# A change to a kernel

A Trainium2 kernel in raw Bass. Each change is traced through the code before it is run; then its result is given, and at the end why.

## The inputs

From the reference program:

~~~python
D_MODEL = 1024
BATCH = 1
SEQ = 256
DEPTH = 2
CONV_DIM = D_MODEL // 2
CONV_WIDTH = 31
POOL_WINDOWS = (2, 4, 8, 16)
N_POOL_GROUPS = len(POOL_WINDOWS)
POOL_DIM = D_MODEL // 2
POOL_GROUP_DIM = POOL_DIM // N_POOL_GROUPS
POOL_GROUP_OUT = D_MODEL // N_POOL_GROUPS
IN_SPLITS = (CONV_DIM, 2 * CONV_DIM, 2 * CONV_DIM + POOL_DIM, 2 * CONV_DIM + POOL_DIM + D_MODEL)
IN_COLS = 2 * CONV_DIM + POOL_DIM + 2 * D_MODEL
D_FF = 2816
N_EXPERTS = 8
TOP_K = 2
D_FF_EXPERT = 3584
RMS_EPS = 1e-6
LN_EPS = 1e-5
kernel_name = "hybrid_conv_pool_gated_moe_trunk"
_drawn_inputs = setup_inputs
def setup_inputs(seed: int = 0) -> dict:
    key = jax.random.key(seed)
    ks = iter(jax.random.split(key, 32))
    n_dense = (DEPTH + 1) // 2
    n_moe = DEPTH // 2
    f32 = jnp.float32
    def nrm(shape, scale):
        return jax.random.normal(next(ks), shape, f32) * scale
    def gain(shape):
        return 1.0 + 0.02 * jax.random.normal(next(ks), shape, f32)
    return {
        "x": nrm((BATCH, SEQ, D_MODEL), 1.0),
        "mix_norm": gain((DEPTH, D_MODEL)),
        "w_in": nrm((DEPTH, D_MODEL, IN_COLS), D_MODEL ** -0.5),
        "conv_dw": nrm((DEPTH, CONV_WIDTH, CONV_DIM), CONV_WIDTH ** -0.5),
        "conv_dw_b": nrm((DEPTH, CONV_DIM), 0.02),
        "conv_ln_g": gain((DEPTH, CONV_DIM)),
        "conv_ln_b": nrm((DEPTH, CONV_DIM), 0.02),
        "w_conv_out": nrm((DEPTH, CONV_DIM, D_MODEL), CONV_DIM ** -0.5),
        "w_pool": nrm((DEPTH, N_POOL_GROUPS, POOL_GROUP_DIM, POOL_GROUP_OUT), POOL_GROUP_DIM ** -0.5),
        "pool_scale": gain((DEPTH, D_MODEL)),
        "w_out": nrm((DEPTH, D_MODEL, D_MODEL), D_MODEL ** -0.5),
        "ffn_norm": gain((DEPTH, D_MODEL)),
        "dense_w_gate": nrm((n_dense, D_MODEL, D_FF), D_MODEL ** -0.5),
        "dense_w_up": nrm((n_dense, D_MODEL, D_FF), D_MODEL ** -0.5),
        "dense_w_down": nrm((n_dense, D_FF, D_MODEL), D_FF ** -0.5),
        "router_w": nrm((n_moe, D_MODEL, N_EXPERTS), D_MODEL ** -0.5),
        "moe_w_gate": nrm((n_moe, N_EXPERTS, D_MODEL, D_FF_EXPERT), D_MODEL ** -0.5),
        "moe_w_up": nrm((n_moe, N_EXPERTS, D_MODEL, D_FF_EXPERT), D_MODEL ** -0.5),
        "moe_w_down": nrm((n_moe, N_EXPERTS, D_FF_EXPERT, D_MODEL), D_FF_EXPERT ** -0.5),
        "final_norm": gain((D_MODEL,)),
    }
def setup_inputs(seed=0):
    import zlib
    import numpy as np
    out = dict(_drawn_inputs(seed))
    spreads = {}
    factors = {}
    for name, (base, spread) in spreads.items():
        noise = np.random.default_rng([zlib.crc32(name.encode()), seed]).standard_normal(out[name].shape)
        drawn = base * np.exp(spread * noise) if base else spread * noise
        out[name] = __import__('jax').numpy.asarray(drawn.astype(out[name].dtype))
    for name, factor in factors.items():
        out[name] = (out[name] * factor).astype(out[name].dtype)
    return out
~~~

## The kernel

This version passes the check below. Parts that the changes do not touch are left out, as marked.

~~~python
from contextlib import ExitStack
import numpy as np
import concourse.bass as bass
from concourse import mybir
ALU = mybir.AluOpType
ACT = mybir.ActivationFunctionType
AX_X = mybir.AxisListType.X
F32 = mybir.dt.float32
F32R = mybir.dt.float32r
I32 = mybir.dt.int32
P = 128
UNIT = 2048
# ... lines 13 to 15 left out
OVER = 3
# ... lines 17 to 20 left out
        self.per_item, self.n, self.item = per_item, {}, None
    def at(self, sem, n):
        per = self.per_item.get(sem.name, 0)
        return n if self.item is None or not per else self.item * per + n
    def next(self, sem, step=1):
        self.n[sem.name] = self.n.get(sem.name, 0) + step
        return self.at(sem, self.n[sem.name])
def trunk_kernel(nc, x, mix_norm, w_in, conv_dw, conv_dw_b, conv_ln_g, conv_ln_b, w_conv_out, w_pool, pool_scale,
                 w_out, ffn_norm, dense_w_gate, dense_w_up, dense_w_down, router_w, moe_w_gate, moe_w_up,
                 moe_w_down, final_norm, out):
    _, S, D = x.shape
    L = w_in.shape[0]
    TAPS, CD = conv_dw.shape[1:]
    GROUPS, GD, GO = w_pool.shape[1:]
    FD = dense_w_gate.shape[2]
    E, _, FE = moe_w_gate.shape[1:]
    TB = S // P
    KD = D // P
    CC = CD // P
    N = 512
    PAD = TAPS - 1
    WINDOWS = (2, 4, 8, 16)
    REACH = max(WINDOWS)
# ... lines 44 to 64 left out
    FC = FE // N
    DC = FD // N
# ... lines 67 to 86 left out
    def dense_units():
# ... lines 88 to 95 left out
        last = 4 * (DC - 1)
        return units + half + [column_unit(d, last, c) for c in (0, N)] + row_units(d, 4 * DC, 2)
    MIXER = 2 * 7 + 1 + 2 + 4
    STREAM = mixer_units(0) + dense_units() + mixer_units(1)
    U0 = len(STREAM)
    UI = FC * 6
    assert U0 == 2 * MIXER + 33 and U0 % SPLIT == 0 and UI % SPLIT == 0 and UI % RAW == 0
    def item_units(e):
# ... lines 104 to 106 left out
        for c in range(FC):
            units += slab_units(g, c * N) + slab_units(u, c * N)
            if c:
                units += row_units(d, (c - 1) * 4, 4)
# ... lines 111 to 118 stand in the diff
    ring_order = [(U0 + j) % RAW for j in range(RAW)] + list(range(RAW, PLACES))
    seldom = [place for turn, place in enumerate(ring_order) if turn not in (0, 4)]
    rest = [j for j in range(UI) if j not in OFTEN]
    assert len(rest) % len(seldom) == 0
# ... lines 123 to 139 left out
    for slot in range(PLACES):
        PER_ITEM[f"raw_landed{slot}"] = 16 * item_place.count(slot)
    def where(n, in_loop):
# ... lines 143 to 148 stand in the diff
        def sem(name):
            return ctx.enter_context(nc.semaphore(name))
        vecs = sb("vecs", [P, 56])
        small = sb("small", [P, 16])
        items = sb("items", [P, 8], I32)
# ... lines 154 to 157 left out
        xs = sb("xs", [P, TB, D])
        work = sb("work", [P, TB, D])
        hT_hi = sb("hT_hi", [P, KD, S], F32R)
        hT_lo = sb("hT_lo", [P, KD, S], F32R)
        tokA = sb("tokA", [P, TB, N])
        tokP = sb("tokP", [P, TB, N])
# ... lines 164 to 168 left out
        onehot, spreadT = sb("onehot", [P, TB, P], F32R), sb("spreadT", [P, TB, P], F32R)
        y_hi, y_lo = sb("y_hi", [P, D], F32R), sb("y_lo", [P, D], F32R)
# ... lines 171 to 185 left out
        def carve(*shape):
            n = int(np.prod(shape))
            flat = tap_prod[:, :, :].rearrange("p a b -> p (a b)")[:, carved[0]:carved[0] + n]
            carved[0] += n
            names = "abc"[:len(shape)]
            return flat.rearrange(f"p ({' '.join(names)}) -> p {' '.join(names)}", **dict(zip(names, shape)))
        ones = carve(P)
# ... lines 193 to 198 stand in the diff
        expert = carve(E)
        earlier = carve(E, E)
        over = carve(2, E)
        over_sum = carve(E, E)
        over_sel = carve(OVER, E)
        over_idx = carve(OVER, E)
        over_part = carve(OVER, TB, E)
# ... lines 206 to 218 stand in the diff
        act_lo = cT_lo[:, :].rearrange("p (b f t) -> p b f t", b=TB, f=4)
        late_hi = dT_hi[:, :].rearrange("p (b f t) -> p b f t", b=TB, f=4)
        late_lo = dT_lo[:, :].rearrange("p (b f t) -> p b f t", b=TB, f=4)
# ... lines 222 to 225 left out
        bank = [ctx.enter_context(nc.psum_tensor(f"bank{i}", [P, N], F32)) for i in range(8)]
        piece_landed = [sem(f"piece_landed{i}") for i in range(FIRST * PIECES)]
        raw_landed = [sem(f"raw_landed{i}") for i in range(PLACES)]
        hi_ready, lo_ready, unit_used = sem("hi_ready"), sem("lo_ready"), sem("unit_used")
        x_landed = [sem(f"x_landed{h}") for h in range(2)]
        vecs_landed, taps_landed, rw_landed = sem("vecs_landed"), sem("taps_landed"), sem("rw_landed")
        gain_landed, consts_ready, pool_step = sem("gain_landed"), sem("consts_ready"), sem("pool_step")
# ... lines 233 to 241 stand in the diff
        gates_ready, gate_p_scaled = sem("gates_ready"), sem("gate_p_scaled")
        uT_done, uT_ready, conv_step = sem("uT_done"), sem("uT_ready"), sem("conv_step")
        prod_ready, prod_added = sem("prod_ready"), sem("prod_added")
        pooled_done, dT_hi_ready, dT_ready = sem("pooled_done"), sem("dT_hi_ready"), sem("dT_ready")
        mean_done, centred, centred_sq, var_done = sem("mean_done"), sem("centred"), sem("centred_sq"), sem("var_done")
        std_ready, normed, silu_conv = sem("std_ready"), sem("normed"), sem("silu_conv")
        cT_ready = sem("cT_ready")
        yp_merged, yc_gated, merged_ready = sem("yp_merged"), sem("yc_gated"), sem("merged_ready")
        silu_ready, act_ready = sem("silu_ready"), sem("act_ready")
        actT_landed, actT_hi, actT_ready = sem("actT_landed"), sem("actT_hi"), sem("actT_ready")
        y_hi_ready, y_ready = sem("y_hi_ready"), sem("y_ready")
# ... lines 253 to 260 stand in the diff
        class MixerBanks:
            def __init__(self, low, high, x0, x1):
                self.low, self.high, self.x = low, high, x0 + x1
# ... lines 264 to 279 left out
        DENSE = DenseBanks(*MIX0.following())
# ... lines 281 to 293 left out
        def _(sp):
# ... lines 295 to 334 left out
            sp.wait_ge(tables_ready, 1)
            n_items = sp.value_load(items[0:1, 0:1], min_val=E, max_val=E + OVER)
            with sp.If(n_items > E):
                with sp.Fori(E, n_items) as i:
                    seen.item = i
# ... lines 340 to 349 stand in the diff
            steps = [0]
            def step(ins):
                steps[0] += 1
                ins.then_inc(pool_step, 1)
                pool.wait_ge(pool_step, steps[0])
            step(pool.memset(ident[:, :], 0.0))
            step(pool.affine_select(out=ident[:, :], in_=ident[:, :], compare_op=ALU.not_equal, fill=1.0, base=0,
                                    pattern=[[-1, P]], channel_multiplier=1))
# ... lines 358 to 361 left out
            pool.memset(small[:, 12:13], 0.0).then_inc(consts_ready, 1)
# ... lines 363 to 365 left out
            for g, w in enumerate(WINDOWS):
# ... lines 367 to 370 left out
                for band, cols in ((band_0, P + REACH), (band_1, P)):
                    step(pool.affine_select(out=band[:, g, :], in_=band[:, g, :], compare_op=ALU.is_ge, fill=0.0, base=0,
                                            pattern=[[1, cols]], channel_multiplier=-1))
                    step(pool.affine_select(out=band[:, g, :], in_=band[:, g, :], compare_op=ALU.is_ge, fill=0.0,
                                            base=w - 1, pattern=[[-1, cols]], channel_multiplier=1))
                    step(pool.tensor_tensor(band[:, g, 0:P], band[:, g, 0:P], ident[:, :], ALU.subtract))
            pool.memset(small[:, 12:13], 0.0).then_inc(consts_ready, 1)
            inverse_root()
            def router_constants():
                step(pool.memset(ones[:, :], 1.0))
                step(pool.affine_select(out=before[:, :], in_=ones[:, :], compare_op=ALU.is_gt, fill=0.0, base=0,
                                        pattern=[[1, P]], channel_multiplier=-1))
                step(pool.iota(slot_int[:, :], pattern=[[1, P]], base=0, channel_multiplier=0))
                step(pool.tensor_copy(slot_no[:, :], slot_int[:, :]))
                for e in range(E):
                    pool.memset(rev[:, :, e:e + 1], float(E - e))
                    pool.memset(expert[:, e:e + 1], float(e))
# ... lines 388 to 393 stand in the diff
            for l in range(L):
                for c, first, n, before_this in ADDS:
# ... lines 396 to 399 left out
                    pool.tensor_tensor(conv[:, c, :], part, tap_prod[:, (len(PRODUCTS) * l + n) % PRODS, :],
                                       ALU.add).then_inc(prod_added, 1)
                pool.wait_ge(gain_landed, seen.next(gain_landed, 16))
                pool.wait_ge(gates_ready, seen.next(gates_ready, 2 * TB))
                for h in range(2):
                    for b in range(TB):
                        pool.wait_ge(gates_ready, seen.next(gates_ready))
                        part = gate_p[:, b, h * N:(h + 1) * N]
                        pool.tensor_tensor(part, part, row_gain[:, h * N:(h + 1) * N], ALU.mult).then_inc(gate_p_scaled, 1)
                if l == L - 1:
# ... lines 410 to 438 stand in the diff
            unit = [0]
            def split_to(n):
                while unit[0] < n:
                    u = unit[0]
                    slot, landed, _ = where(u, seen.item is not None)
                    act.wait_ge(raw_landed[slot], seen.at(raw_landed[slot], landed))
                    if u >= SPLIT:
                        act.wait_ge(unit_used, seen.at(unit_used, u - SPLIT + 1))
                    width = unit_width(u)
                    act.activation(w_hi[:, u % SPLIT, 0:width], place[slot][:, 0:width], ACT.Copy).then_inc(hi_ready, 1)
                    unit[0] += 1
            def rstd(b):
                return small[:, 6 + b:7 + b]
# ... lines 452 to 454 left out
            def operand_block(k, dst, gain, block_of):
                scale = 1.0 if gain is None else vecs[:, gain + k:gain + k + 1]
# ... lines 457 to 464 left out
            def tap_products(l, n):
                while prods[0] < len(PRODUCTS) * l + n:
                    c, j = PRODUCTS[prods[0] - len(PRODUCTS) * l]
                    if prods[0] >= PRODS:
                        old_l, old = divmod(prods[0] - PRODS, len(PRODUCTS))
                        act.wait_ge(prod_added, len(ADDS) * old_l + PRODUCT_USED[old])
                    tap = taps[:, l, CC * j + c:CC * j + c + 1]
                    bias = vecs[:, V_CB + CC * l + c:V_CB + CC * l + c + 1] if j == 0 else 0.0
                    act.activation(tap_prod[:, prods[0] % PRODS, :], uT[:, c, j:j + S], ACT.Identity, scale=tap,
                                   bias=bias).then_inc(prod_ready, 1)
                    prods[0] += 1
# ... lines 476 to 509 left out
            def mixer(l, U, M):
# ... lines 511 to 514 left out
                def sigmoid_of_b(i, banks):
                    act.wait_ge(unit_used, seen.at(unit_used, U + 2 + 2 * i))
                    for b in range(TB):
                        act.activation(tokA[:, b, i * S:(i + 1) * S], bank[banks[b]][:, S:2 * S], ACT.Sigmoid,
                                       scale=rstd(b)).then_inc(sig_ready, 1)
                def u_columns(i):
                    act.wait_ge(uT_done, seen.next(uT_done))
                    act.activation(uT[:, 2 * i:2 * i + 2, PAD:], bank[M.u[i]][:, :].rearrange("p (c t) -> p c t", c=2),
                                   ACT.Copy).then_inc(uT_ready, 1)
# ... lines 524 to 528 left out
                tap_products(l, 7)
                if l == 0:
# ... lines 531 to 558 stand in the diff
                tap_products(l, 46)
                split_to(U + 15)
# ... lines 561 to 565 left out
                for i in range(2):
                    act.wait_ge(pooled_done, seen.next(pooled_done))
                    act.activation(dT_hi[:, 2 * i * S:2 * (i + 1) * S], bank[M.pooled[i]][:, :], ACT.Copy).then_inc(dT_hi_ready, 1)
                act.wait_ge(var_done, seen.next(var_done))
                act.activation(ln_std[:, :], bank[M.var][:, 0:S], ACT.Sqrt, bias=small[:, 13:14]).then_inc(std_ready, 1)
# ... lines 571 to 616 left out
            for k in (0, 1, 4, 5):
                if k % 2 == 0:
                    act.wait_ge(xT_done, seen.next(xT_done, 1 if k == 0 else 2))
                g = V_FFN + KD + k
                act.activation(hT[:, k, :], bank[R_X[k // 2]][:, (k % 2) * S:(k % 2 + 1) * S], ACT.Copy,
                               scale=vecs[:, g:g + 1]).then_inc(routerT_act, 1)
            act.wait_ge(x_ready, seen.next(x_ready, 2 * TB))
            for b in range(TB):
                sum_of_squares(b)
            act.wait_ge(logitsT_done, 1)
# ... lines 627 to 637 stand in the diff
                        act.wait_ge(tokT_landed, seen.next(tokT_landed))
# ... lines 639 to 652 stand in the diff
            act.wait_ge(diff_ready, seen.next(diff_ready))
# ... lines 654 to 675 stand in the diff
                    act.activation(tokA[:, 0, :], bank[0][:, :], ACT.Silu).then_inc(silu_ready, 1)
                split_to(U0 + UI - 1)
# ... lines 678 to 686 stand in the diff
        def _(dve):
            seen = Seen(PER_ITEM)
            unit = [0]
            steps = [0]
            def step(ins):
                steps[0] += 1
                ins.then_inc(dve_step, 1)
                dve.wait_ge(dve_step, steps[0])
            def split_to(n):
                while unit[0] < n:
                    u = unit[0]
                    dve.wait_ge(hi_ready, seen.at(hi_ready, pieces(u + 1)))
# ... lines 699 to 703 left out
            def rstd(b):
                return small[:, 6 + b:7 + b]
# ... lines 706 to 708 left out
            def operand_block(k, hi, lo, gain, block_of):
                scale = 1.0 if gain is None else vecs[:, gain + k:gain + k + 1]
# ... lines 711 to 901 left out
            def router_operand(k):
                if k % 2 == 0:
                    dve.wait_ge(xT_done, 2 * L * KD // 2 + k // 2 + 1)
                g = V_FFN + KD + k
                dve.tensor_scalar(hT[:, k, :], bank[R_X[k // 2]][:, (k % 2) * S:(k % 2 + 1) * S], vecs[:, g:g + 1], None,
                                  ALU.mult).then_inc(routerT_dve, 1)
            router_operand(2)
            router_operand(3)
            add_to_x(1, MIX1.out, all_of(U0))
            router_operand(6)
# ... lines 912 to 918 stand in the diff
            LG = bank[1][:, 0:TB * E].rearrange("p (b e) -> p b e", b=TB)
            dve.wait_ge(logits_done, seen.next(logits_done))
            def best(values, v, sel):
                step(dve.tensor_reduce(pair[:, v, :], values, AX_X, ALU.max))
                for b in range(TB):
                    ins = dve.scalar_tensor_tensor(route[:, CAND, b, :], values[:, b, :], pair[:, v, b:b + 1], rev[:, b, :],
                                                   ALU.is_equal, ALU.mult)
                step(ins)
                step(dve.tensor_reduce(pair[:, 2, :], r(CAND), AX_X, ALU.max))
                step(dve.tensor_tensor(r(sel), rev[:, :, :], per_e(pair[:, 2, :]), ALU.is_equal))
            best(LG, 0, SEL1)
# ... lines 930 to 941 stand in the diff
            slots, combs = table(slot_of, 1, E), table(comb_of, 1, E)
            dve.wait_ge(rank_done, seen.next(rank_done))
            dve.wait_ge(mask_ready, 1)
            step(dve.scalar_tensor_tensor(r(POS), bank[3][:, 0:TB * E].rearrange("p (b e) -> p b e", b=TB), -NOWHERE,
                                          r(MASK), ALU.add, ALU.mult))
            step(dve.tensor_scalar(slots, r(POS), NOWHERE, None, ALU.add))
            def gather_matrix(column):
# ... lines 949 to 956 stand in the diff
            step(dve.tensor_tensor(over_sum[:, :, :], earlier[:, :, :], over[:, 0, :].unsqueeze(1).to_broadcast([P, E, E]), ALU.mult))
            step(dve.tensor_reduce(over[:, 1, :], over_sum[:, :, :], AX_X, ALU.add))
            step(dve.tensor_reduce(over_val[:, N_OVER, 0:1], over[:, 0, :], AX_X, ALU.add))
            dve.tensor_scalar(items[:, 0:1], over_val[:, N_OVER, 0:1], float(E), None, ALU.add)
            for k in range(OVER):
                ins = dve.scalar_tensor_tensor(over_sel[:, k, :], over[:, 1, :], float(k), over[:, 0, :], ALU.is_equal, ALU.mult)
# ... lines 963 to 968 left out
            def overflow_sums(values):
                for k in range(OVER):
                    ins = dve.tensor_tensor(over_part[:, k, :, :], values, over_sel[:, k, :].unsqueeze(1).to_broadcast([P, TB, E]), ALU.mult)
# ... lines 972 to 983 left out
            def gathered_lo():
                for k in range(KD):
# ... lines 986 to 988 left out
                    dve.scalar_tensor_tensor(tokT_lo[:, k, :], bank[6 + k // 4][:, (k % 4) * P:(k % 4 + 1) * P],
                                             vecs[:, g:g + 1], tokT_hi[:, k, :].bitcast(F32), ALU.mult,
                                             ALU.subtract).then_inc(tokT_ready, 1)
            def rest_of_result():
                for h in range(2):
                    part = slice(h * N, (h + 1) * N)
                    dve.wait_ge(y_hi_ready, seen.next(y_hi_ready))
                    dve.tensor_tensor(y_lo[:, part], bank[4 + h][:, :], y_hi[:, part].bitcast(F32), ALU.subtract).then_inc(y_ready, 1)
            def add_scattered(b, column, banks):
                for h in range(2):
                    dve.wait_ge(scatter_done, seen.next(scatter_done))
                    part = xs[:, b, h * N:(h + 1) * N]
                    dve.scalar_tensor_tensor(part, bank[banks[h]][:, :], comb_of[:, bass.ds(column * TB + b, 1)], part,
                                             ALU.mult, ALU.add).then_inc(scatter_added, 1)
            def item_hidden_lo(slot=0):
                dve.wait_ge(actT_hi, seen.next(actT_hi))
# ... lines 1005 to 1040 stand in the diff
            dve.wait_ge(gain_landed, 16 * (L + 1))
            for b in range(TB):
                dve.wait_ge(sumsq_ready, seen.next(sumsq_ready))
                dve.tensor_scalar(small[:, 2 + b:3 + b], small[:, b:b + 1], 1.0 / D, RMS_EPS, ALU.mult, ALU.add).then_inc(meansq_ready, 1)
            for b in range(TB):
                dve.wait_ge(rstd_ready, seen.next(rstd_ready))
                dve.scalar_tensor_tensor(xs[:, b, :], xs[:, b, :], rstd(b), row_gain[:, :], ALU.mult,
                                         ALU.mult).then_inc(result_ready, 1)
        @block.tensor
        def _(pe):
# ... lines 1051 to 1055 left out
            def slab(U, a_hi, a_lo, banks, fresh=None, amid=None, between=None):
                for j in range(2):
# ... lines 1058 to 1060 left out
                    for b, dst in enumerate(banks):
                        for kk in range(4):
# ... lines 1063 to 1067 left out
                            last = product(dst, a_hi[:, k, b * P:(b + 1) * P], a_lo[:, k, b * P:(b + 1) * P],
# ... lines 1069 to 1075 left out
            def rows(U, units, a_hi, a_lo, dst, start, stop, between=None):
                for j in range(units):
                    pe.wait_ge(lo_ready, seen.at(lo_ready, pieces(U + j + 1)))
                    s = (U + j) % SPLIT
                    for b in range(len(dst)):
                        for kk in range(2):
                            for h in range(2):
                                w = slice(kk * D + h * N, kk * D + (h + 1) * N)
                                last = product(bank[dst[b][h]][:, :], a_hi(2 * j + kk, b), a_lo(2 * j + kk, b),
# ... lines 1085 to 1224 left out
            def last_rows(h):
                s = (U + 32) % SPLIT
                for b in range(TB):
                    for kk in range(2):
                        w = slice(kk * D + h * N, kk * D + (h + 1) * N)
                        last = product(bank[DENSE.out[h][b]][:, :], late_hi[:, b, kk, :], late_lo[:, b, kk, :],
# ... lines 1231 to 1243 left out
            for k in range(KD):
# ... lines 1245 to 1250 left out
                last = nc.tensor.matmul(bank[0][0:E, 0:S], rw[:, k, :], hT[:, k, :], start=k == 0, stop=k == KD - 1)
            last.then_inc(logitsT_done, 1)
            pe.wait_ge(logT_ready, 1)
            for b in range(TB):
                last = nc.tensor.transpose(bank[1][:, b * E:(b + 1) * E], logT[:, b * P:(b + 1) * P], ident[0:E, 0:E])
            last.then_inc(logits_done, 1)
            pe.wait_ge(consts_ready, 3)
            pe.wait_ge(mask_ready, seen.next(mask_ready))
            MASK = 4
            mask = route[:, MASK, :, :]
            nc.tensor.matmul(bank[3][:, 0:TB * E], before[:, :], mask.rearrange("p b e -> p (b e)"), start=True, stop=False)
# ... lines 1262 to 1278 stand in the diff
                    last.then_inc(tokT_landed, 1)
            def spread_transposes():
# ... lines 1281 to 1297 stand in the diff
                for c in range(FC):
                    g = U0 + max(0, 6 * c - 2)
                    if c:
                        pe.wait_ge(silu_ready, seen.at(silu_ready, dense_silu + c))
# ... lines 1302 to 1326 stand in the diff
        "w_out", "ffn_norm", "dense_w_gate", "dense_w_up", "dense_w_down", "router_w", "moe_w_gate", "moe_w_up",
        "moe_w_down", "final_norm"]
_OUTS = [((1, 256, 1024), "float32")]
# ... lines 1330 to 1346 left out
~~~

## The check

Each version is built for the chip and then run in the instruction-level simulator with its race detector on. The run must end, and the outputs must be finite and agree with the reference within bounds. A version can fail by a data race, a semaphore race, a deadlock, NaN or inf, wrong values, a read of memory that it has not written, or a refusal by the build. The simulator fills memory that was never written with NaN and refuses most reads of bytes that still belong to an earlier tile.

## Change 1, to the kernel above

~~~diff
--- before.py
+++ after.py
@@ -111,8 +111,8 @@
         return units + row_units(d, (FC - 1) * 4, 4)
     unit_width = lambda n: UNIT if n >= U0 else STREAM[n][0] * STREAM[n][1]
     PER_ITEM = dict(hi_ready=UI, lo_ready=UI, unit_used=UI, silu_ready=FC, act_ready=FC,
-                    actT_landed=FC, actT_hi=FC, actT_ready=FC, y_hi_ready=2, y_ready=2, onehot_ready=1,
-                    spreadT_landed=1, spreadT_ready=1, scatter_done=4, scatter_added=4, gather_done=2, rows_ready=2,
+                    actT_landed=FC, actT_hi=FC, actT_ready=FC, onehot_ready=1, index_done=1, index_ready=1,
+                    current_ready=1, y_scaled=2, gate_passed=2, item_step=3, scattered=16, rows_landed=16,
                     tokT_landed=2, tokT_hi_ready=KD, tokT_ready=KD)
     PLACES = RAW + 3
     OFTEN = {p: turn for turn, first in ((0, 0), (4, 4)) for p in (first, first + 9, first + 17, first + 25, first + 34)}
@@ -143,6 +143,8 @@
         if not in_loop:
             return place_of[n], landed_at[n], unit_before[n]
         return place_of[n], landed_at[n], unit_before[n + UI] - UI
+    xn_rows = nc.dram_tensor("xn_rows", [S, D], F32).ap()
+    sums = nc.dram_tensor("sums", [S + P, D], F32).ap()
     with ExitStack() as ctx:
         def sb(name, shape, dt=F32):
             return ctx.enter_context(nc.sbuf_tensor(name, shape, dt))
@@ -193,6 +195,7 @@
         before = carve(P)
         slot_no = carve(P)
         slot_int = carve(P).bitcast(I32)
+        row_no = carve(TB)
         logT = carve(S)[0:E, :]
         route = carve(8, TB, E)
         rev = carve(TB, E)
@@ -206,13 +209,18 @@
         over_val = carve(4, OVER)
         over_col = carve(OVER, TB)
         pair = carve(8, TB)
+        token = sb("token", [P, TB, 4], F32R)
+        found = sb("found", [P, 4])
+        next_rows, current_row = sb("next_rows", [P, 2], I32), sb("current_row", [P, 1], I32)
         slot_of = sb("slot_of", [P, TABLE * TB])
         comb_of = sb("comb_of", [P, TABLE * TB])
         vec_rows = work[:, 0, 0:P]
         tap_rows = work[:, 0, P:3 * P].rearrange("p (l c) -> p l c", l=L)
         sq = work[:, 1, :]
+        SLOT_ROW, MINUS_SLOT_ROW, NEXT_SHARE, SHARE = (small[:, i:i + 1] for i in range(8, 12))
+        xn = [t[:, :, :].rearrange("p b n -> p (b n)") for t in (tokA, tokP)]
         junk, tok_rows = gate_c[:, 0, :], gate_p[:, 0, :]
-        xn_hi, xn_lo = (t[:, :, :].rearrange("p (b k) s -> p b (k s)", b=TB) for t in (hT_hi, hT_lo))
+        y_rows = junk
         hT = work[:, :, :].rearrange("p b (k s) -> p (b k) s", s=S)
         ln_std, ln_rstd = sq[:, 0:S], sq[:, S:2 * S]
         act_hi = cT_hi[:, :].rearrange("p (b f t) -> p b f t", b=TB, f=4)
@@ -233,9 +241,10 @@
         vecT_done, vecs_ready = sem("vecT_done"), sem("vecs_ready")
         tapsT_done, taps_ready = sem("tapsT_done"), sem("taps_ready")
         result_ready, out_stored = sem("result_ready"), sem("out_stored")
+        gate_passed, item_step = sem("gate_passed"), sem("item_step")
         sumsq_ready, meansq_ready, rstd_ready = sem("sumsq_ready"), sem("meansq_ready"), sem("rstd_ready")
         first_xT_done = sem("first_xT_done")
-        xn_ready, xT_done, hT_hi_ready, hT_ready = sem("xn_ready"), sem("xT_done"), sem("hT_hi_ready"), sem("hT_ready")
+        xT_done, hT_hi_ready, hT_ready = sem("xT_done"), sem("hT_hi_ready"), sem("hT_ready")
         x_ready, dve_step = sem("x_ready"), sem("dve_step")
         left_done = sem("left_done")
         sig_ready, u_ready, p_ready = sem("sig_ready"), sem("u_ready"), sem("p_ready")
@@ -253,8 +262,10 @@
         routerT_act, routerT_dve, logitsT_done, logT_ready = sem("routerT_act"), sem("routerT_dve"), sem("logitsT_done"), sem("logT_ready")
         logits_done, diff_ready, probs_ready = sem("logits_done"), sem("diff_ready"), sem("probs_ready")
         mask_ready, rank_done, total_done, tables_ready = sem("mask_ready"), sem("rank_done"), sem("total_done"), sem("tables_ready")
-        xn_hi_ready = sem("xn_hi_ready")
-        onehot_ready, gather_done, rows_ready = sem("onehot_ready"), sem("gather_done"), sem("rows_ready")
+        xn_ready, xn_stored, x_stored = sem("xn_ready"), sem("xn_stored"), sem("x_stored")
+        onehot_ready, index_done, index_ready = sem("onehot_ready"), sem("index_done"), sem("index_ready")
+        found_ready, current_ready, y_scaled = sem("found_ready"), sem("current_ready"), sem("y_scaled")
+        scattered, rows_landed, sums_landed = sem("scattered"), sem("rows_landed"), sem("sums_landed")
         tokT_landed, tokT_hi_ready, tokT_ready = sem("tokT_landed"), sem("tokT_hi_ready"), sem("tokT_ready")
         spreadT_landed, spreadT_ready = sem("spreadT_landed"), sem("spreadT_ready")
         scatter_done, scatter_added = sem("scatter_done"), sem("scatter_added")
@@ -340,10 +351,32 @@
                     e = sp.value_load(items[0:1, bass.ds(i - (E - 1), 1)], min_val=0, max_val=E - 1)
                     for j, unit in enumerate(item_units(e)):
                         load(U0 + j, unit)
+            sp.wait_ge(scattered, n_items * 16)
+            for b in range(TB):
+                sp.dma_start(xs[:, b, :], sums[b * P:(b + 1) * P, :]).then_inc(sums_landed, 16)
             for b in range(TB):
                 sp.wait_ge(result_ready, b + 1)
                 sp.dma_start(out[0, b * P:(b + 1) * P, :], xs[:, b, :]).then_inc(out_stored, 16)
             sp.wait_ge(out_stored, 16 * TB)
+        def run_items(eng, seen, unit, item):
+            base = dict(seen.n)
+            item(0)
+            for name, n in seen.n.items():
+                assert n - base.get(name, 0) in (0, PER_ITEM.get(name, 0)), name
+            def loop_body(i):
+                seen.n = dict(base)
+                seen.item, unit[0] = i, U0
+                item(i)
+            with eng.Fori(1, E) as i:
+                loop_body(i)
+            seen.item = None
+            eng.wait_ge(tables_ready, 1)
+            n_items = eng.value_load(items[0:1, 0:1], min_val=E, max_val=E + OVER)
+            with eng.If(n_items > E):
+                with eng.Fori(E, n_items) as i:
+                    loop_body(i)
+            seen.n, seen.item = dict(base), n_items
+            return n_items
         @block.gpsimd
         def _(pool):
             seen = Seen(PER_ITEM)
@@ -388,6 +421,11 @@
                     if e:
                         pool.memset(earlier[:, e, 0:e], 1.0)
                     pool.memset(earlier[:, e, e:E], 0.0)
+                step(pool.iota(slot_int[:, 0:TB], pattern=[[P, TB]], base=0, channel_multiplier=1))
+                step(pool.tensor_copy(row_no[:, :], slot_int[:, 0:TB]))
+                step(pool.tensor_scalar(SLOT_ROW, row_no[:, 0:1], float(S), None, ALU.add))
+                pool.tensor_scalar(MINUS_SLOT_ROW, SLOT_ROW, -1.0, None, ALU.mult)
+                pool.memset(small[:, 14:15], 0.0)
                 pool.memset(slot_of[:, :], NOWHERE)
                 step(pool.memset(comb_of[:, :], 0.0))
                 pool.memset(small[:, 12:13], 0.0).then_inc(consts_ready, 1)
@@ -410,29 +448,31 @@
                     router_constants()
                 for _ in range(2 if l == 0 else 1):
                     inverse_root()
+            def gate_opened():
+                pool.tensor_tensor(small[:, 15:16], small[:, 14:15], small[:, 14:15], ALU.add).then_inc(gate_passed, 1)
+            def fetch_rows():
+                pool.indirect_dma_start(tok_rows, None, xn_rows, bass.IndirectOffsetOnAxis(ap=next_rows[:, 1:2], axis=0),
+                                        bounds_check=S - 1).then_inc(rows_landed, 16)
+            def item(i):
+                pool.wait_ge(gate_passed, seen.at(gate_passed, 1))
+                pool.wait_ge(y_scaled, seen.next(y_scaled, 2))
+                gate_opened()
+                pool.indirect_dma_start(sums, bass.IndirectOffsetOnAxis(ap=current_row[:, 0:1], axis=0), y_rows, None,
+                                        bounds_check=S + P - 1, compute_op=ALU.add).then_inc(scattered, 16)
+                pool.wait_ge(gate_passed, seen.next(gate_passed, 2))
+                pool.wait_ge(index_ready, seen.next(index_ready))
+                gate_opened()
+                fetch_rows()
+            pool.wait_ge(index_ready, seen.next(index_ready))
+            pool.wait_ge(xn_stored, 16 * TB)
+            fetch_rows()
+            pool.wait_ge(x_stored, 16 * TB)
+            gate_opened()
+            run_items(pool, seen, [0], item)
             for b in range(TB):
                 pool.wait_ge(meansq_ready, seen.next(meansq_ready))
                 pool.tensor_tensor(small[:, 6 + b:7 + b], small[:, 2 + b:3 + b], small[:, 4 + b:5 + b],
                                    ALU.pow).then_inc(rstd_ready, 1)
-        def run_items(eng, seen, unit, item):
-            base = dict(seen.n)
-            item(0)
-            for name, n in seen.n.items():
-                assert n - base.get(name, 0) in (0, PER_ITEM.get(name, 0)), name
-            def loop_body(i):
-                seen.n = dict(base)
-                seen.item, unit[0] = i, U0
-                item(i)
-            with eng.Fori(1, E) as i:
-                loop_body(i)
-            seen.item = None
-            eng.wait_ge(tables_ready, 1)
-            n_items = eng.value_load(items[0:1, 0:1], min_val=E, max_val=E + OVER)
-            with eng.If(n_items > E):
-                with eng.Fori(E, n_items) as i:
-                    loop_body(i)
-            seen.n, seen.item = dict(base), n_items
-            return n_items
         @block.scalar
         def _(act):
             seen = Seen(PER_ITEM)
@@ -531,28 +571,28 @@
                     act.dma_start(row_gain[:, :], pool_scale[0:1, :].to_broadcast([P, D])).then_inc(gain_landed, 16)
                     act.dma_start(rw[:, :, :], router_w[0].rearrange("(k p) e -> p k e", p=P)).then_inc(rw_landed, 16)
                 split_to(U + 6)
-                tap_products(l, 8)
+                tap_products(l, 10)
                 sigmoid_of_b(1, M.high)
                 split_to(U + 7)
                 u_columns(1)
-                tap_products(l, 11)
+                tap_products(l, 14)
                 split_to(U + 8)
-                tap_products(l, 15)
+                tap_products(l, 18)
                 gate_half(U + 6, 0, M.low)
                 split_to(U + 9)
-                tap_products(l, 20)
+                tap_products(l, 22)
                 split_to(U + 10)
-                tap_products(l, 24)
+                tap_products(l, 27)
                 gate_half(U + 8, 1, M.high)
                 split_to(U + 11)
-                tap_products(l, 29)
+                tap_products(l, 31)
                 split_to(U + 12)
-                tap_products(l, 33)
+                tap_products(l, 36)
                 gate_half(U + 10, 2, M.low)
                 split_to(U + 13)
-                tap_products(l, 38)
+                tap_products(l, 40)
                 split_to(U + 14)
-                tap_products(l, 42)
+                tap_products(l, 44)
                 act.wait_ge(unit_used, seen.at(unit_used, U + 12))
                 for b in range(TB):
                     act.activation(tokP[:, b, :], bank[M.high[b]][:, :], ACT.Copy, scale=rstd(b)).then_inc(p_ready, 1)
@@ -627,11 +667,12 @@
             act.activation(logT[:, :], bank[0][0:E, 0:S], ACT.Copy).then_inc(logT_ready, 1)
             act.wait_ge(rstd_ready, seen.next(rstd_ready))
             for b in range(TB):
-                act.activation(xn_hi[:, b, :], xs[:, b, :], ACT.Copy, scale=rstd(b)).then_inc(xn_hi_ready, 1)
-            def gathered_rows():
-                for h in range(2):
-                    act.wait_ge(gather_done, seen.next(gather_done))
-                    act.activation(tok_rows[:, h * N:(h + 1) * N], bank[6 + h][:, :], ACT.Copy).then_inc(rows_ready, 1)
+                act.activation(xn[b], xs[:, b, :], ACT.Copy, scale=rstd(b)).then_inc(xn_ready, 1)
+            act.wait_ge(xn_ready, TB)
+            for b in range(TB):
+                act.dma_start(xn_rows[b * P:(b + 1) * P, :], xn[b]).then_inc(xn_stored, 16)
+            for b in range(TB):
+                act.dma_start(sums[b * P:(b + 1) * P, :], xs[:, b, :]).then_inc(x_stored, 16)
             def gathered_hi():
                 for k in range(KD):
                     if k % 4 == 0:
@@ -639,14 +680,13 @@
                     g = V_FFN + KD + k
                     act.activation(tokT_hi[:, k, :], bank[6 + k // 4][:, (k % 4) * P:(k % 4 + 1) * P], ACT.Copy,
                                    scale=vecs[:, g:g + 1]).then_inc(tokT_hi_ready, 1)
-            def result_of_item():
+            def rows_of_item():
                 act.wait_ge(unit_used, seen.at(unit_used, U0))
+                act.wait_ge(current_ready, seen.next(current_ready))
+                if seen.item is not None:
+                    act.wait_ge(scattered, seen.at(scattered, 0))
                 for h in range(2):
-                    act.activation(y_hi[:, h * N:(h + 1) * N], bank[4 + h][:, :], ACT.Copy).then_inc(y_hi_ready, 1)
-            def scatter_matrix():
-                act.wait_ge(spreadT_landed, seen.next(spreadT_landed))
-                act.activation(spreadT[:, :, :], bank[3][:, 0:TB * P].rearrange("p (b t) -> p b t", b=TB),
-                               ACT.Copy).then_inc(spreadT_ready, 1)
+                    act.activation(y_rows[:, h * N:(h + 1) * N], bank[4 + h][:, :], ACT.Copy, scale=SHARE).then_inc(y_scaled, 1)
             def item_hidden_hi(slot=0):
                 act.wait_ge(actT_landed, seen.next(actT_landed))
                 act.activation(act_hi[:, slot, :, :], bank[2][:, :].rearrange("p (f t) -> p f t", f=4), ACT.Copy).then_inc(actT_hi, 1)
@@ -654,22 +694,18 @@
             act.activation(pair[:, 4, :], pair[:, 3, :], ACT.Sigmoid).then_inc(probs_ready, 1)
             act.activation(pair[:, 5, :], pair[:, 3, :], ACT.Sigmoid, scale=-1.0).then_inc(probs_ready, 1)
             split_to(U0 + 3)
-            seen.next(gather_done, 2)
+            act.wait_ge(xn_stored, 16 * TB)
             used_before = TB * (DC + 1)
             def item(i):
                 split_to(U0 + 1)
                 gathered_hi()
                 split_to(U0 + 3)
-                result_of_item()
+                rows_of_item()
                 for c in range(FC):
                     g = U0 + max(0, 6 * c - 2)
                     split_to(g + 4)
                     if c:
                         item_hidden_hi()
-                    if c == 3:
-                        scatter_matrix()
-                    if c == 5:
-                        gathered_rows()
                     split_to(g + 5)
                     act.wait_ge(unit_used, seen.at(unit_used, g + 2))
                     act.wait_ge(act_ready, seen.at(act_ready, used_before + c))
@@ -678,9 +714,12 @@
                 item_hidden_hi(1)
                 split_to(U0 + UI)
             run_items(act, seen, unit, item)
-            result_of_item()
+            act.wait_ge(unit_used, seen.at(unit_used, U0))
+            for h in range(2):
+                act.activation(y_hi[:, h * N:(h + 1) * N], bank[4 + h][:, :], ACT.Copy).then_inc(y_hi_ready, 1)
+            seen.item = None
             for b in range(TB):
-                act.wait_ge(scatter_added, seen.at(scatter_added, 2 * (b + 1)))
+                act.wait_ge(scatter_added, 2 * (b + 1))
                 act.activation(junk, xs[:, b, :], ACT.Square, accum_out=small[:, b:b + 1]).then_inc(sumsq_ready, 1)
                 act.wait_ge(sumsq_ready, seen.next(sumsq_ready))
         @block.vector
@@ -912,7 +951,6 @@
             router_operand(7)
             mean_squares()
             dve.wait_ge(consts_ready, 3)
-            dve.memset(spreadT[:, :, :].bitcast(F32), 0.0)
             per_e = lambda v: v.unsqueeze(2).to_broadcast([P, TB, E])
             CAND, SEL1, LG2, SEL2, MASK, POS, T1, T2 = range(8)
             r = lambda i: route[:, i, :, :]
@@ -930,12 +968,9 @@
             step(dve.scalar_tensor_tensor(r(LG2), r(SEL1), -3.0e38, LG, ALU.mult, ALU.add))
             best(r(LG2), 1, SEL2)
             dve.tensor_tensor(r(MASK), r(SEL1), r(SEL2), ALU.add).then_inc(mask_ready, 1)
-            def xn_rest(b):
-                dve.wait_ge(xn_hi_ready, seen.next(xn_hi_ready))
-                return dve.scalar_tensor_tensor(xn_lo[:, b, :], xs[:, b, :], rstd(b), xn_hi[:, b, :].bitcast(F32), ALU.mult,
-                                                ALU.subtract)
+            dve.tensor_copy(token[:, :, 0], row_no[:, :])
+            dve.tensor_scalar(token[:, :, 1], row_no[:, :], 0.0, 1.0, ALU.mult, ALU.add)
             dve.wait_ge(rstd_ready, seen.next(rstd_ready))
-            xn_rest(0)
             step(dve.tensor_tensor(pair[:, 2, :], pair[:, 0, :], pair[:, 1, :], ALU.subtract))
             dve.tensor_tensor(pair[:, 3, :], pair[:, 2, :], small[:, 6:8], ALU.mult).then_inc(diff_ready, 1)
             table = lambda t, i, n: t[:, i * TB:(i + n) * TB].rearrange("p (i b) -> p b i", b=TB)
@@ -949,8 +984,25 @@
                 for b in range(TB):
                     ins = dve.tensor_scalar(onehot[:, b, :], slot_no[:, :], slot_of[:, bass.ds(column * TB + b, 1)], None, ALU.is_equal)
                 return ins
-            gather_matrix(1)
-            xn_rest(1).then_inc(onehot_ready, 1)
+            gather_matrix(1).then_inc(onehot_ready, 1)
+            def item_step_of(ins):
+                ins.then_inc(item_step, 1)
+                dve.wait_ge(item_step, seen.next(item_step))
+            def shares(column):
+                part = comb_of[:, bass.ds(column * TB, TB)]
+                item_step_of(dve.tensor_copy(token[:, :, 2], part))
+                return dve.tensor_tensor(token[:, :, 3], part, token[:, :, 2].bitcast(F32), ALU.subtract)
+            def slot_rows():
+                dve.tensor_scalar(next_rows[:, 1:2], found[:, 0:1], 0.0, None, ALU.add)
+                item_step_of(dve.scalar_tensor_tensor(found[:, 1:2], found[:, 1:2], MINUS_SLOT_ROW, SLOT_ROW, ALU.mult, ALU.add))
+                dve.tensor_tensor(next_rows[:, 0:1], found[:, 0:1], found[:, 1:2], ALU.add).then_inc(index_ready, 1)
+            def read_found(n):
+                dve.wait_ge(index_done, seen.next(index_done))
+                item_step_of(dve.tensor_copy(found[:, 0:n], bank[3][:, 0:n]))
+            def next_share():
+                dve.tensor_tensor(NEXT_SHARE, found[:, 2:3], found[:, 3:4], ALU.add)
+            read_found(2)
+            slot_rows()
             N_OVER, HAS, SHIFT, INDEX = range(4)
             dve.wait_ge(total_done, 1)
             step(dve.tensor_scalar(over[:, 0, :], bank[2][:, 0:E], float(P), None, ALU.is_gt))
@@ -1005,36 +1057,45 @@
                 dve.tensor_tensor(act_lo[:, slot, :, :], bank[2][:, :].rearrange("p (f t) -> p f t", f=4),
                                   act_hi[:, slot, :, :].bitcast(F32), ALU.subtract).then_inc(actT_ready, 1)
             combination_table()
-            for h in range(2):
-                dve.wait_ge(gather_done, h + 1)
-                dve.tensor_copy(tok_rows[:, h * N:(h + 1) * N], bank[6 + h][:, :]).then_inc(rows_ready, 1)
+            dve.wait_ge(tables_ready, 1)
+            shares(1).then_inc(onehot_ready, 1)
+            dve.tensor_scalar(current_row[:, 0:1], SLOT_ROW, 0.0, None, ALU.add)
+            dve.memset(SHARE, 0.0).then_inc(current_ready, 1)
+            read_found(4)
+            next_share()
             split_to(U0 + 3)
             def item(i):
                 split_to(U0 + 1)
                 gathered_lo()
                 split_to(U0 + 3)
-                rest_of_result()
                 for c in range(FC):
                     g = U0 + max(0, 6 * c - 2)
                     split_to(g + 4)
                     if c:
                         item_hidden_lo()
-                    if c == 2:
-                        add_scattered(1, i, (6, 7))
                     if c == 3:
-                        dve.wait_ge(spreadT_landed, seen.next(spreadT_landed))
-                        gather_matrix(i + 2).then_inc(onehot_ready, 1)
+                        dve.wait_ge(scattered, seen.next(scattered, 16))
+                        dve.tensor_copy(SHARE, NEXT_SHARE)
+                        dve.tensor_copy(current_row[:, 0:1], next_rows[:, 0:1]).then_inc(current_ready, 1)
+                        gather_matrix(i + 2)
+                        shares(i + 2).then_inc(onehot_ready, 1)
                     split_to(g + (5 if c == 0 else 6 if c == FC - 1 else 7))
                     dve.wait_ge(silu_ready, seen.next(silu_ready))
                     dve.wait_ge(unit_used, seen.at(unit_used, g + 4))
                     dve.tensor_tensor(tokP[:, 0, :], bank[1][:, :], tokA[:, 0, :], ALU.mult).then_inc(act_ready, 1)
-                    if c == 1:
-                        add_scattered(0, i, (6, 7))
+                    if c == 4:
+                        read_found(4)
+                        next_share()
+                        slot_rows()
                 split_to(U0 + UI - 1)
                 item_hidden_lo(1)
                 split_to(U0 + UI)
             n_items = run_items(dve, seen, unit, item)
+            gather_matrix(n_items).then_inc(onehot_ready, 1)
+            dve.wait_ge(spreadT_landed, 1)
+            dve.tensor_copy(spreadT[:, :, :], bank[3][:, 0:TB * P].rearrange("p (b t) -> p b t", b=TB)).then_inc(spreadT_ready, 1)
             rest_of_result()
+            dve.wait_ge(sums_landed, 16 * TB)
             add_scattered(0, n_items, (6, 7))
             add_scattered(1, n_items, (0, 1))
             seen.item = None
@@ -1262,17 +1323,14 @@
             nc.tensor.matmul(bank[3][:, E:2 * E], ones[:, :], mask[:, 0, :], start=False, stop=True).then_inc(rank_done, 1)
             nc.tensor.matmul(bank[2][:, 0:E], ones[:, :], mask[:, 0, :], start=True, stop=False)
             nc.tensor.matmul(bank[2][:, 0:E], ones[:, :], mask[:, 1, :], start=False, stop=True).then_inc(total_done, 1)
-            def gather():
+            def find_rows(n):
                 pe.wait_ge(onehot_ready, seen.next(onehot_ready))
+                for b in range(TB):
+                    last = nc.tensor.matmul(bank[3][:, 0:n], onehot[:, b, :], token[:, b, 0:n], start=b == 0, stop=b == TB - 1)
+                last.then_inc(index_done, 1)
+            def gathered_transposes():
+                pe.wait_ge(rows_landed, seen.next(rows_landed, 16))
                 for h in range(2):
-                    for b in range(TB):
-                        for part in (xn_hi, xn_lo):
-                            last = nc.tensor.matmul(bank[6 + h][:, :], onehot[:, b, :], part[:, b, h * N:(h + 1) * N],
-                                                    start=b == 0 and part is xn_hi, stop=b == TB - 1 and part is xn_lo)
-                    last.then_inc(gather_done, 1)
-            def gathered_transposes():
-                for h in range(2):
-                    pe.wait_ge(rows_ready, seen.next(rows_ready))
                     for k in range(4):
                         last = nc.tensor.transpose(bank[6 + h][:, k * P:(k + 1) * P], tok_rows[:, (4 * h + k) * P:(4 * h + k + 1) * P],
                                                    ident[:, :])
@@ -1281,17 +1339,16 @@
                 for b in range(TB):
                     last = nc.tensor.transpose(bank[3][:, b * P:(b + 1) * P], onehot[:, b, :].bitcast(F32), ident[:, :])
                 last.then_inc(spreadT_landed, 1)
-            def scatter(b, banks, after=False):
+            def scatter(b, banks):
                 for h in range(2):
                     if b == 0:
                         pe.wait_ge(y_ready, seen.next(y_ready))
-                    elif after:
-                        pe.wait_ge(scatter_added, seen.next(scatter_added))
                     part = slice(h * N, (h + 1) * N)
                     nc.tensor.matmul(bank[banks[h]][:, :], spreadT[:, b, :], y_hi[:, part], start=True, stop=False)
                     nc.tensor.matmul(bank[banks[h]][:, :], spreadT[:, b, :], y_lo[:, part], start=False,
                                      stop=True).then_inc(scatter_done, 1)
-            gather()
+            find_rows(2)
+            find_rows(4)
             gathered_transposes()
             dense_silu = TB * (DC + 1)
             def item(i):
@@ -1302,25 +1359,20 @@
                     slab(g, tokT_hi, tokT_lo, low[:1], fresh=tokT_ready if c == 0 else None,
                          between=(lambda: hidden_transposes(1, 4, (2,))) if c else None)
                     slab(g + 2, tokT_hi, tokT_lo, low[1:])
-                    if c == 1:
-                        scatter(0, (6, 7))
-                    if c == 2:
-                        spread_transposes()
                     if c == 4:
-                        pe.wait_ge(scatter_added, seen.next(scatter_added, 2))
-                        pe.wait_ge(spreadT_ready, seen.next(spreadT_ready))
-                        gather()
+                        find_rows(4)
                     if c == 5:
                         gathered_transposes()
                     if c:
                         pe.wait_ge(actT_ready, seen.next(actT_ready))
                         rows(g + 4, 2, hidden(act_hi), hidden(act_lo), [(4, 5)], c == 1, False,
                              between=(lambda: hidden_transposes(1, 4, (2,))) if c == FC - 1 else None)
-                    if c == 1:
-                        scatter(1, (6, 7), after=True)
                 pe.wait_ge(actT_ready, seen.next(actT_ready))
                 rows(U0 + UI - 2, 2, lambda f, b: act_hi[:, 1, f, :], lambda f, b: act_lo[:, 1, f, :], [(4, 5)], False, True)
             run_items(pe, seen, [0], item)
+            pe.wait_ge(onehot_ready, seen.next(onehot_ready))
+            spread_transposes()
+            pe.wait_ge(spreadT_ready, 1)
             scatter(0, (6, 7))
             scatter(1, (0, 1))
 _INS = ["x", "mix_norm", "w_in", "conv_dw", "conv_dw_b", "conv_ln_g", "conv_ln_b", "w_conv_out", "w_pool", "pool_scale",
~~~

### Trace

1. The diff, hunk by hunk.
   - PER_ITEM drops the y, spreadT, scatter and gather entries. It adds index, current, `y_scaled`, gate, item_step, `scattered` and `rows_landed`.
   - DRAM scratch `xn_rows [S, D]` and `sums [S + P, D]` are new.
   - `row_no` is carved; `token`, `found`, `next_rows` and `current_row` are allocated; small columns 8 to 11 are named, and 14 and 15 come into use. `xn` aliases tokA/tokP, and `y_rows` aliases gate_c.
   - Semaphores are added and moved, and `xn_ready` is redeclared.
   - SP reloads xs from `sums`, and `run_items` moves up.
   - Pool gets the iota constants, row fetches, accumulate scatters and gates.
   - ACT gets new `tap_products` counts, the xn stores and `rows_of_item`.
   - DVE gets token, share and index arithmetic, plus one final spread matrix.
   - PE gets `find_rows` into bank 3, with matrix scatter only at the end.

2. Pool gate counts. The pre-loop `gate_opened()` brings gate_passed to 1. Item 0 waits 1, opens (2), waits 2, opens (3). Item 1 waits 2*1+1 = 3, then 4. Item 7 waits 15, then 16. The step per item is 2, as PER_ITEM says. The waited value is always what the previous increment reaches.

3. index and row counts. `index_ready` gets 1 before the loop and 1 per item at c == 4. Pool waits 1, then i+2, so item 0 waits 2. `rows_landed` gets 16 before the loop; PE waits 16, then 32+16i. Could two fetches share the semaphore in flight? The next fetch needs index_ready, which needs index_done from PE at c == 4. That follows PE's transposes of the earlier rows, which waited for the full count. The same chain protects tok_rows and `next_rows[:, 1:2]` from overwrite.

4. item_step. Before the loop: read_found(2), slot_rows, shares(1), read_found(4) make 4. In an item: shares, read_found, slot_rows make 3, matching `item_step=3`. onehot_ready gets 2 before the loop, one per item and one at the end; PE's last wait is n_items+3, which equals the total.

5. Which item gets which share? `gather_matrix(1)` and `shares(1)` describe expert 0. At item 0, c == 3, SHARE and current_row take expert 0's values, and then column 2 is prepared for expert 1. Item 1 scales bank 4/5, which then hold expert 0's result. Item 0 itself uses SHARE 0 and rows S+p. A middle item i scatters item i-1. The last item's result uses column n_items through the matrix path, and `add_scattered(…, n_items, …)` multiplies by the same column. The indexing agrees.

6. Slot arithmetic. `row_no` is P*b+p. An occupied slot has found1 = 1 and gives the row itself; an empty one gives 0+S+p. Rows in one scatter are distinct, so the duplicate-index warning of the Trainium skill's "DMA: Bandwidth & Descriptors" does not bite. The maximum is S+P-1, in bounds. Row numbers up to 255 are small integers; the share is split into hi and remainder.

7. Removing `scatter(0, (6, 7))` removes PE's y_ready wait before `rows` restarts banks 4/5. Does anything hold PE back until ACT has read them? PE waits actT_ready at c == 1. DVE increments it after actT_hi, and ACT issues actT_hi after `rows_of_item`. The Trainium skill's PSUM page calls ScalarE's queue strict FIFO, so that chain covers both reads. For item 0, ACT also waits current_ready, which comes after DVE's earlier bank reads.

8. y_rows. ACT of item i ≥ 1 waits `scattered` at 16i, the full count of all earlier scatters, before rewriting. Item 0 has none. Pool waits y_scaled 2i+2. Since that follows the wait on `scattered`, accumulate DMAs never overlap, which answers the read-modify-write warning. DVE waits 16(i+1) before changing current_row and SHARE.

9. Is there a cycle? DVE at c == 3 waits for scatter i. That needs y_scaled from ACT after split_to(U0+3) and unit_used U0, none of which needs DVE past c == 0. At c == 4 DVE waits index_done; PE needs its slabs, whose units DVE has split up to g+7, and onehot_ready given at c == 3. PE at c == 5 needs rows from pool, which needs index_ready. No cycle.

10. Bank 3. The rank read precedes the first onehot_ready. The first result is read before the second onehot_ready, and the pre-loop second before the third at c == 3. The final spread transposes follow the last read_found. `find_rows(2)` reads token columns 0 and 1, both written before `gather_matrix(1).then_inc`. Columns 2 and 3 are written before `find_rows(4)`. Dropping the spreadT memset is covered: its first reader waits spreadT_ready.

11. xn. ACT fills tokA and tokP, waits `xn_ready, TB`, stores, and waits `xn_stored, 16 * TB` before items. DVE's tokP write follows silu_ready. The first fetch waits xn_stored. Whether left-out lines ever incremented the old `xn_ready` cannot be seen.

12. xs. SP waits `n_items * 16` on scattered; pool had waited x_stored first, so the store has read xs. DVE waits sums_landed 32 before adding. `scatter_added` has four increments, and ACT waits 2 and 4.

13. Same-engine read after write. `next_share()` before the loop has no step, and it is read at item 0, c == 3. DVE's splits feed PE through lo_ready, and DVE then waits unit_used, a completed chain past it. MINUS_SLOT_ROW and small 14 are followed by a stepped memset and consts_ready. Left-out uses of small columns 8 to 11 cannot be excluded.

14. `tap_products(l, 10)` now precedes `u_columns(1)`, where 8 did. If product 8 or 9 read uT channels 2 or 3, those bytes would be unwritten in layer 0. PRODUCTS and PRODS are left out. After `u_columns(1)` no printed wait separates it from products 10 to 14 either, which suggests that the early products concern the first channels. Open, but mild.

15. Dump rows. `x_stored` fills sums rows 0 to S-1 only. The first scatter adds into S to S+P-1, which nothing wrote. The accumulate reads those bytes, NaN in the simulator, and writes NaN back. SP reloads only `b * P:(b + 1) * P` for b = 0, 1, so the dump rows never reach xs, and outputs stay clean. The danger is only a check on the DMA's own accumulate read; the Trainium skill does not say.

16. Weighing. Counts, buffer reuse and bank hand-overs close. The riskiest new access is the accumulate into unwritten dump rows, kept from the result by the reload of `sums[b * P:(b + 1) * P, :]`. Behind it stand the earlier tap products. A pass is forecast; if it fails, NaN or an unwritten read at the dump rows is the likeliest way.

Verdict before the run: it passes the check (chance of passing: 64 in 100).

### Result

The version passed the check. It also gave the right result on a Trainium2 chip.

## Why change 1 passed

A near version failed with a data race:

~~~text
RaceCondition: Single-core race (core 0)
READ(token) without proper synchronization with prior op WRITE(token) which is DVE instruction #633, but this READ is only synchronized with DVE instructions through #624.
Prior Instruction I-4123 : DVE TensorCopy out=[dt.float32r@token_set+2:[[8, 128], [4, 2]]] in=[dt.float32@comb_of_set:R[DVE_tmp_4124][[26, 128], [1, 2]]]  update:S[dve_step]++1
Current Instruction I-4127 : DVE TensorTensor wait:S[dve_step]>=44 out=[dt.float32r@token_set+3:[[8, 128], [4, 2]]] in=[dt.float32@comb_of_set:R[DVE_tmp_4124][[26, 128], [1, 2]], dt.float32@token_set+2:[[8, 128], [4, 2]]] op=AluOpType.subtract  update:S[onehot_ready]++1
~~~

From that version to this one:

~~~diff
--- before.py
+++ after.py
@@ -113,5 +113,5 @@
     PER_ITEM = dict(hi_ready=UI, lo_ready=UI, unit_used=UI, silu_ready=FC, act_ready=FC,
                     actT_landed=FC, actT_hi=FC, actT_ready=FC, onehot_ready=1, index_done=1, index_ready=1,
-                    current_ready=1, y_scaled=2, gate_passed=2, scattered=16, rows_landed=16,
+                    current_ready=1, y_scaled=2, gate_passed=2, item_step=3, scattered=16, rows_landed=16,
                     tokT_landed=2, tokT_hi_ready=KD, tokT_ready=KD)
     PLACES = RAW + 3
@@ -242,5 +242,5 @@
         tapsT_done, taps_ready = sem("tapsT_done"), sem("taps_ready")
         result_ready, out_stored = sem("result_ready"), sem("out_stored")
-        gate_passed = sem("gate_passed")
+        gate_passed, item_step = sem("gate_passed"), sem("item_step")
         sumsq_ready, meansq_ready, rstd_ready = sem("sumsq_ready"), sem("meansq_ready"), sem("rstd_ready")
         first_xT_done = sem("first_xT_done")
@@ -986,15 +986,18 @@
                 return ins
             gather_matrix(1).then_inc(onehot_ready, 1)
+            def item_step_of(ins):
+                ins.then_inc(item_step, 1)
+                dve.wait_ge(item_step, seen.next(item_step))
             def shares(column):
                 part = comb_of[:, bass.ds(column * TB, TB)]
-                step(dve.tensor_copy(token[:, :, 2], part))
+                item_step_of(dve.tensor_copy(token[:, :, 2], part))
                 return dve.tensor_tensor(token[:, :, 3], part, token[:, :, 2].bitcast(F32), ALU.subtract)
             def slot_rows():
                 dve.tensor_scalar(next_rows[:, 1:2], found[:, 0:1], 0.0, None, ALU.add)
-                step(dve.scalar_tensor_tensor(found[:, 1:2], found[:, 1:2], MINUS_SLOT_ROW, SLOT_ROW, ALU.mult, ALU.add))
+                item_step_of(dve.scalar_tensor_tensor(found[:, 1:2], found[:, 1:2], MINUS_SLOT_ROW, SLOT_ROW, ALU.mult, ALU.add))
                 dve.tensor_tensor(next_rows[:, 0:1], found[:, 0:1], found[:, 1:2], ALU.add).then_inc(index_ready, 1)
             def read_found(n):
                 dve.wait_ge(index_done, seen.next(index_done))
-                step(dve.tensor_copy(found[:, 0:n], bank[3][:, 0:n]))
+                item_step_of(dve.tensor_copy(found[:, 0:n], bank[3][:, 0:n]))
             def next_share():
                 dve.tensor_tensor(NEXT_SHARE, found[:, 2:3], found[:, 3:4], ALU.add)
~~~

The easiest place to break is the same-engine read in `shares`: `token[:, :, 2]` is written, then read by the subtract. The VectorE page says that its DRAIN does not make such a read safe, so a wait or an explicit drain must order it.

The near version used `step`, whose target `steps[0]` is a Python number fixed when the loop body is traced. The message shows `wait:S[dve_step]>=44` on an instruction whose column comes from a register. `dve_step` only grows in the printed code, so on a repeated trip that wait is already met. The read was synchronized only through #624, while the write was #633. That the failing trip is a repeat is likely; the message gives no trip number.

Here `item_step_of` waits `seen.next(item_step)`. Four steps come before the items and three in each, so item i waits 3i+5, 3i+6 and 3i+7: 5, 6, 7 for item 0, and 8 first for item 1. `item_step=3` makes the target follow the register. `slot_rows` and `read_found` had the same fixed target and changed with it. The rule comes from the code and the VectorE page; the message names the pair.

The trace in hindsight. Step 4 decided it: it counts 4 and 3 increments against `item_step=3`. It does not say that a fixed `step` target would go stale inside `Fori`, which is what the near version shows, so the closest risk was counted but not named.



The pass settles for the simulator the doubt of step 15 over the unwritten dump rows, the early products of step 14 and the `xn_ready` doubt of step 11. Steps 11 and 14, and the small-column doubt in step 13, rested on left-out lines. The DVE bank reads that step 7 places before `current_ready` are also unprinted. The chip's right result is reported separately.

To carry over. When a same-engine semaphore step is used in a runtime-loop body, check that its wait target grows with the loop register, and that the increments per trip equal the per-item constant.
